# A change to a kernel

A Trainium2 kernel in raw Bass. Each change is traced through the code before it is run; then its result is given, and at the end why.

## The inputs

From the reference program:

~~~python
D_MODEL = 1024
BATCH = 1
SEQ = 256
DEPTH = 1
HEAD_DIM = 64
NSA_HEADS = 8
NSA_GROUPS = 2
NSA_REP = NSA_HEADS // NSA_GROUPS
CMP_BLOCK = 32
CMP_STRIDE = 16
CMP_HIDDEN = 256
SEL_BLOCK = 64
SEL_TOPK = 16
NSA_WINDOW = 512
NSA_QBLOCK = 128
SWA_HEADS = 8
SWA_KV_HEADS = 2
SWA_REP = SWA_HEADS // SWA_KV_HEADS
SWA_WINDOW = 128
SWA_QBLOCK = 128
D_FF = 4 * D_MODEL
NUM_BUCKETS = 32
MAX_DISTANCE = 1024
N_BIAS_HEADS = NSA_HEADS + SWA_HEADS
RMS_EPS = 1e-6
NSA_Q_DIM = NSA_HEADS * HEAD_DIM
NSA_KV_DIM = NSA_GROUPS * HEAD_DIM
SWA_Q_DIM = SWA_HEADS * HEAD_DIM
SWA_KV_DIM = SWA_KV_HEADS * HEAD_DIM
IN_SIZES = (NSA_Q_DIM,) + (NSA_KV_DIM,) * 6 + (3 * NSA_HEADS, SWA_Q_DIM, SWA_KV_DIM, SWA_KV_DIM, D_MODEL, D_MODEL)
IN_DIM = int(sum(IN_SIZES))
IN_OFFSETS = tuple(int(o) for o in np.cumsum(IN_SIZES)[:-1])
DEPTH_2 = 2
N_A_LAYERS = DEPTH_2 // 2
N_B_LAYERS = DEPTH_2 - N_A_LAYERS
POOL_WINDOWS = (2, 4, 8, 16)
N_POOL_GROUPS = len(POOL_WINDOWS)
HEAD_DIM_2 = 128
def setup_inputs(seed=0):
    out = dict(first_inputs(seed))
    for name, value in second_inputs(seed + 1).items():
        if name != "x":
            out[name + "_2"] = value
    return out
def setup_inputs(seed=0):
    import zlib
    import numpy as np
    out = dict(_drawn_inputs(seed))
    spreads = {}
    factors = {'attn_sinks': 6.858, 'kv_norm_2': 4.908, 'k_norm_2': 8.0, 'q_norm_2': 8.0}
    for name, (base, spread) in spreads.items():
        noise = np.random.default_rng([zlib.crc32(name.encode()), seed]).standard_normal(out[name].shape)
        drawn = base * np.exp(spread * noise) if base else spread * noise
        out[name] = jnp.asarray(drawn.astype(out[name].dtype))
    for name, factor in factors.items():
        out[name] = (out[name] * factor).astype(out[name].dtype)
    return out
~~~

## The kernel

This version passes the check below. Parts that the changes do not touch are left out, as marked.

~~~python
from contextlib import ExitStack
import math
import numpy as np
import concourse.bass as bass
from concourse import mybir
F32 = mybir.dt.float32
F32R = mybir.dt.float32r
ALU = mybir.AluOpType
ACT = mybir.ActivationFunctionType
AX = mybir.AxisListType
P = 128
T = 256
D = 1024
KT = D // P
# ... lines 15 to 19 left out
SLOT = 2048
# ... lines 21 to 23 left out
NMOD = 20
# ... lines 25 to 43 left out
MLP_ORDER = [("g", 0, 0), ("g", 0, 1)]
# ... lines 45 to 52 left out
    return sum(32 if m in TWO_LOADS else 16 for m in range(n % 3, n + 1, 3))
PAIR_MODS = [(0, 1), (2, 3), (4, 5), (6, 7), (18, 19), (8, 17), (9, 10), (11, 12), (13, 14), (15, 16)]
# ... lines 55 to 69 left out
PIECES = []
WINDOW = {}
# ... lines 72 to 103 stand in the diff
    if _where[0] in START:
        PIECES_AT[START[_where[0]] + _where[1]] = _r[0]
    else:
        WINDOW[_where] = _r
# ... lines 108 to 161 left out
def build(nc, A, cst_dram, onehot_dram, dmask_dram, band_dram, bias_dram, out):
    with ExitStack() as ctx:
        def sb(name, shape, dt=F32):
            return ctx.enter_context(nc.sbuf_tensor(name, shape, dt))
        def sem(name):
            return ctx.enter_context(nc.semaphore(name))
# ... lines 168 to 173 left out
        acc = sb("acc", [P, 3, SLOT])
        xt = sb("xt", [P, 2, D])
        full = sb("full", [P, KT, T])
        uhi = sb("uhi", [P, KT, T], F32R)
        ulo = sb("ulo", [P, KT, T], F32R)
# ... lines 179 to 184 left out
        vec = sb("vec", [P, 112])
        adab = sb("adab", [P, NMOD * KT])
        mods = sb("mods", [P, NMOD, KT])
        scal = sb("scal", [P, 8, KT])
        st = sb("st", [P, 2, 8])
        csilu = sb("csilu", [P, KT])
        eps = sb("eps", [P, 1])
# ... lines 192 to 197 left out
        bank = [ctx.enter_context(nc.psum_tensor(f"bank{i}", [P, 512], F32)) for i in range(8)]
        def const(name):
            return cst[:, CST[name][0]:CST[name][1]]
        ident, ones = const("ident"), const("ones")
        SA = {"ffn0": 0, "ffn1": 2, "kv": 3, "ffn2": 4, "moba": 5, "ffn3": 6}
# ... lines 203 to 236 left out
        mix_t = cols(mix, 0, 2, D)
        wide_t = cols(wide, 0, 2, D)
        def xs_of(e):
            return mix_t if e else wide_t
        act_g = cols(mix, 0, 2, 256)
        hf2 = cols(mix, 512, 2, 256)
        hf5 = cols(mix, 0, 2, 512)
        full2 = cols(mix, 0, KT, T)
# ... lines 245 to 272 left out
        f_root = sem("f_root")
# ... lines 274 to 276 left out
        lo_done = sem("lo_done")
        pe_done = sem("pe_done")
        ada_used = sem("ada_used")
        ada_sum = sem("ada_sum")
        mods_done = sem("mods_done")
# ... lines 282 to 288 left out
        x_ready = sem("x_ready")
# ... lines 290 to 295 stand in the diff
        u2_hi = sem("u2_hi")
# ... lines 297 to 360 left out
        act_own = sem("act_own")
# ... lines 362 to 377 left out
        def vrow(name):
            return slice(VEC[name], VEC[name] + 8)
# ... lines 380 to 418 left out
        def hidden_bank(name, i, t):
            return bank[t] if i == 0 else bank[4 + t]
        F_END = {1: START["mlp"], 2: START["ffn0"], 3: START["pool"], 4: START["ffn1"], 5: START["kv"],
                 6: START["wq"], 7: START["ffn3"], 8: N_SLOTS}
        F_ROW = {1: 1, 2: 2, 3: 0, 4: 1, 5: 2, 6: 1, 7: 2, 8: 0}
# ... lines 424 to 431 stand in the diff
            else:
                eng.wait_ge(f_ready, 3 * (v - 1) + 2 * t + c + 1)
        @block.sync
        def _(sp):
            def slot(n, view, src):
                if before(n):
                    sp.wait_ge(lo_done, before(n))
# ... lines 439 to 441 left out
            def job(j):
                pair, k = j // KT, j % KT
                rows = slice(k * P, k * P + P)
# ... lines 445 to 597 left out
        def _(pe):
# ... lines 599 to 604 left out
            def u_part(o, n, k, wk, t, start, stop):
                return mm3(o, uhi[:, k, tokens(t)], ulo[:, k, tokens(t)], v4(whi, n)[:, wk, :], v4(wlo, n)[:, wk, :],
                           start, stop)
            def partition_sum(r):
                pair, which, mod, half, at, col = PIECES[r]
                pe.wait_ge(ada_used, KT * (pair + 1))
# ... lines 611 to 617 stand in the diff
                else:
                    ins = nc.tensor.matmul(bank[at][:], ones, a[:, 512 * half:512 * half + 512], start=True, stop=True)
                ins.then_inc(ada_sum, 1)
            def piece(n):
                if n in PIECES_AT:
                    pe.wait_ge(mods_done, PIECES_AT[n])
# ... lines 624 to 667 stand in the diff
                pe.wait_ge(lo_done, n + 1)
# ... lines 669 to 671 left out
                ins.then_inc(pe_done, 1)
# ... lines 673 to 913 left out
            def first_values(i):
                pair = [(u, *units[u]) for u in (2 * i, 2 * i + 1)]
# ... lines 916 to 966 left out
            for q in range(4):
# ... lines 968 to 977 left out
                ins.then_inc(pe_done, 1)
# ... lines 979 to 981 left out
            b = START["mlp"]
            first_chunk(b, 1, [hidden_bank("mlp", 0, t) for t in range(2)])
            for i in range(1, MLP_N):
                o = [hidden_bank("mlp", i, t) for t in range(2)]
                if i == 1:
                    window_taken(1)
                if i > 1:
                    pe.wait_ge(h_full, 2 * i)
                u_slot(b + MLP_AT["g", i, 0], 0, o)
                turn_h(2 * i - 2, i - 1, hf5, 0)
# ... lines 992 to 1001 left out
            def ffn(name, e):
# ... lines 1003 to 1012 left out
                for i in range(1, FFN_N):
                    o = [hidden_bank(name, i, t) for t in range(2)]
                    if i > 1:
                        pe.wait_ge(h_full, 2 * (c0 + i))
                    elif name == "ffn2":
                        pe.wait_ge(k_done, 2)
                    if i == 1 and e in (2, 4):
                        window_taken(e)
                    u_slot(b + FFN_AT["g", i, 0], 0, o)
                    if i == 1 and name == "ffn2":
                        pe.wait_ge(k_done, 4)
                    turn_h(p0 + i - 1, c0 + i - 1, hf2, 0)
# ... lines 1025 to 1038 left out
            def windows(t, c):
                pe.wait_ge(pool_h, 2 * t + c + 1)
                for k in range(4):
                    kk = 4 * c + k
# ... lines 1043 to 1046 left out
                ins.then_inc(u_turned, 1)
            def windows_across():
                pe.wait_ge(x_ready, 12)
                for kk in range(KT):
                    nc.tensor.matmul(bank[2 + kk // 4][:, kk % 4 * P:kk % 4 * P + 16], wide_t[:, 0, kk * P:(kk + 1) * P],
# ... lines 1052 to 1058 stand in the diff
                                      ulo[:, 2 * g + k, tokens(t)], v8(whi, n)[:, 2 * g + k, :],
                                      v8(wlo, n)[:, 2 * g + k, :], k == 0, k == 1)
                    ins.then_inc(pe_done if t and c else f_ready, 1)
            n = START["pool"]
            pe.wait_ge(pool_in, 32)
# ... lines 1064 to 1076 stand in the diff
                for h in range(2):
# ... lines 1078 to 1080 left out
                ins.then_inc(done, 1)
            b = START["kv"]
            first_chunk(b, 5, bank[4:6])
# ... lines 1084 to 1090 stand in the diff
                turn_heads(p, k_t, bank[4 + p], k_turned)
# ... lines 1092 to 1146 left out
        def _(act):
            own = [0]
            def link(ins):
                own[0] += 1
                ins.then_inc(act_own, 1)
                act.wait_ge(act_own, own[0])
            def conv(n):
                if n >= N_SLOTS:
                    return
                act.wait_ge(loaded[ring(n)], filled(n))
                if before(n):
                    act.wait_ge(pe_done, before(n))
                if n in QUERY_SLOTS:
                    for g in range(2):
                        ins = nc.scalar.activation(paired(whi, n, g), grouped(raw, n, g), ACT.Copy)
                else:
                    ins = nc.scalar.activation(whi[:, ring(n), :], raw[:, ring(n), :], ACT.Copy)
                ins.then_inc(hi_done, 1)
            def conv_tiles(n):
                act.wait_ge(loaded[ring(n)], filled(n))
                for k in range(4):
                    nc.scalar.activation(paired_tile(whi, n, k), grouped_tile(raw, n, k),
                                         ACT.Copy).then_inc(hi_done if k == 3 else tile_hi, 1)
            LN_EXP, SILU, GELU = "natural_log_exp_and_others", "silu_and_others", "gelu_apprx_tanh_and_others"
            def cell(t, at):
# ... lines 1172 to 1223 stand in the diff
            act.wait_ge(eps_ready, 1)
# ... lines 1225 to 1228 left out
            nc.scalar.activation(st[:, :, 3], st[:, :, 3], ACT.Exp, scale=-0.5).then_inc(root0, 1)
            def first_high(c):
                for t in range(2):
                    act.wait_ge(u_full, 2 * c + t + 1)
# ... lines 1233 to 1355 left out
            def y_high(c):
                for q in (2 * c, 2 * c + 1):
                    act.wait_ge(y_turned, q + 1)
                    nc.scalar.activation(uhi[:, 2 * q:2 * q + 2, :], bank[4 + q][:], ACT.Copy).then_inc(y_hi, 1)
            act.wait_ge(pe_done, UP + 3)
# ... lines 1361 to 1363 left out
            act.wait_ge(pe_done, UP + 4)
            y_high(1)
# ... lines 1366 to 1372 stand in the diff
                    act.wait_ge(pe_done, PIECE_SLOT[p - 2] + 1)
                nc.scalar.activation(hb(p)[0], bank[6][:], ACT.Copy).then_inc(h_hi, 1)
# ... lines 1375 to 1381 stand in the diff
                if kind == "g" and i > 0:
# ... lines 1383 to 1387 left out
                if at > 0:
# ... lines 1389 to 1395 stand in the diff
                    if (kind, q) == ("g", 0) and i > 0:
                        h_high(p0 + i - 1)
                    if (kind, q) == ("g", 1):
                        act.wait_ge(pe_done, b + at + 1)
# ... lines 1400 to 1408 left out
            for t in range(2):
# ... lines 1410 to 1432 stand in the diff
                    s = slice(h * P, (h + 1) * P)
# ... lines 1434 to 1472 left out
            act.wait_ge(pe_done, b + 4)
# ... lines 1474 to 1479 left out
            act.wait_ge(pe_done, b + 6)
# ... lines 1481 to 1487 stand in the diff
                heads_copy(p, k2, bank[4 + p], k_turned, k_done)
            act.wait_ge(pe_done, b + 8)
            u2_high(1)
            conv(b + 10)
            nc.scalar.preload_act_table_set(SILU)
# ... lines 1493 to 1499 stand in the diff
            q_take(0, 4, [(t, bank[t][:]) for t in range(2)])
# ... lines 1501 to 1505 left out
            act.wait_ge(pe_done, b + 3)
# ... lines 1507 to 1544 left out
            act.wait_ge(s_pv, NU + 8)
# ... lines 1546 to 1552 stand in the diff
            own = [0]
            def link(ins):
                own[0] += 1
                ins.then_inc(dve_own, 1)
                dve.wait_ge(dve_own, own[0])
            def job(j):
                pair, k = j // KT, j % KT
# ... lines 1560 to 1569 left out
            def conv(n):
                if n >= N_SLOTS:
                    return
                dve.wait_ge(hi_done, n + 1)
                if n in QUERY_SLOTS:
                    for g in range(2):
                        ins = nc.vector.tensor_tensor(paired(wlo, n, g), grouped(raw, n, g),
                                                      paired(whi, n, g).bitcast(F32), ALU.subtract)
                else:
                    ins = nc.vector.tensor_tensor(wlo[:, ring(n), :], raw[:, ring(n), :],
                                                  whi[:, ring(n), :].bitcast(F32), ALU.subtract)
                ins.then_inc(lo_done, 1)
                for j in JOBS_AT.get(n, ()):
                    job(j)
            def conv_half(n, half):
                if half == 0:
                    dve.wait_ge(hi_done, n + 1)
                s = slice(SLOT // 2 * half, SLOT // 2 * (half + 1))
                ins = nc.vector.tensor_tensor(wlo[:, ring(n), s], raw[:, ring(n), s], whi[:, ring(n), s].bitcast(F32),
                                              ALU.subtract)
                if half:
                    ins.then_inc(lo_done, 1)
# ... lines 1592 to 1594 left out
            GAIN_OF = {1: ("ffn0", norm_g(0, 0)), 7: ("ffn1", norm_g(0, 2)),
# ... lines 1596 to 1598 left out
            def take_sums(pieces):
# ... lines 1600 to 1606 stand in the diff
                        dve.wait_ge(row_in[f"c{m}"], 16)
                        c = crow[ROW_OF[m]][:, 512 * half:512 * half + 512]
                        nc.vector.scalar_tensor_tensor(out=c, in0=bank[at][:], scalar=0.0 if m == 3 else 1.0, in1=c,
                                                       op0=ALU.add, op1=ALU.add).then_inc(mods_done, 1)
# ... lines 1611 to 1624 stand in the diff
            def take_window(v, parts=(0, 1)):
                take_sums([r for part in parts for r in WINDOW.get((v, part), ())])
            def add_x(v, t, c):
                s = slice(512 * c, 512 * c + 512)
                w = F_WEIGHT[v] if v in F_WEIGHT else st[:, t, 7:8]
                wait_f(dve, v, t, c)
# ... lines 1631 to 1676 stand in the diff
            dve.wait_ge(mix_pre_done, 1)
            dve.wait_ge(root0, 1)
            for c in range(2):
                for t in range(2):
                    s = slice(512 * c, 512 * c + 512)
                    nc.vector.tensor_scalar(wide_t[:, t, s], xt[:, t, s], st[:, t, 3:4], None, ALU.mult).then_inc(u0_ready, 1)
# ... lines 1683 to 1861 left out
            conv(b + 3)
# ... lines 1863 to 1869 stand in the diff
                dve.wait_ge(h_hi, p + 1)
                nc.vector.tensor_tensor(hb(p)[1], bank[6][:], hb(p)[0].bitcast(F32), ALU.subtract).then_inc(h_lo, 1)
            for at, (kind, i, q) in enumerate(MLP_ORDER[:-2]):
# ... lines 1873 to 1877 left out
                take_piece(b + at)
            b = START["ffn0"]
            dve.wait_ge(row_in["mlp_post"], 16)
            turn(2, b, scal[:, SA["ffn0"], :], mods[:, 0, :])
            take_window(2)
            conv(b + 2)
            def gains_on_angles(r):
                dve.wait_ge(rotary_in, 64 * (r + 1))
# ... lines 1886 to 1910 left out
            def pool_input(t):
                dve.wait_ge(pool_root, t + 1)
                for c in range(2):
                    s = slice(512 * c, 512 * c + 512)
                    link(nc.vector.scalar_tensor_tensor(out=wide_t[:, t, s], in0=xt[:, t, s], scalar=st[:, t, 3:4],
                                                        in1=crow[4][:, s], op0=ALU.mult, op1=ALU.mult))
# ... lines 1917 to 1923 stand in the diff
# ... lines 1924 to 1932 left out
# ... lines 1933 to 1944 stand in the diff
            b = START["kv"]
            turn(5, b, scal[:, SA["kv"], :], mods[:, 18, :])
# ... lines 1947 to 1954 stand in the diff
                link(nc.vector.tensor_tensor(dst, src, cos, ALU.mult))
# ... lines 1956 to 1992 left out
# ... lines 1993 to 1999 stand in the diff
                dve.wait_ge(q_taken, t + 1)
# ... lines 2001 to 2050 left out
def kernel(**inputs):
# ... lines 2052 to 2061 left out
    for name, a in tables.items():
        arrays[name] = a
        tabs.append(nc.dram_tensor(name, a.shape, F32, kind="ExternalInput").ap())
# ... lines 2065 to 2069 left out
~~~

## The check

Each version is built for the chip and then run in the instruction-level simulator with its race detector on. The run must end, and the outputs must be finite and agree with the reference within bounds. A version can fail by a data race, a semaphore race, a deadlock, NaN or inf, wrong values, a read of memory that it has not written, or a refusal by the build. The simulator fills memory that was never written with NaN and refuses most reads of bytes that still belong to an earlier tile. The race detector takes semaphore waits and drains, with what follows from them, as order. Queue order serves between TensorE's matmuls and transposes, except in the row-tile case below; on another engine it does not order a compute instruction's write after an earlier compute instruction's read, whatever the distance. It also counts as data races, when nothing orders them, two engines on one PSUM bank and 32-partition quadrant, reads included; two matmuls from different row tiles of one tiling mode into one bank and quadrant; and two Pool instructions in which different Q7 cores both read or both write the same 16 partitions, the cores being counted from each operand's start partition. A wait on an engine's compute instruction covers its earlier compute instructions. Most reads of SBUF or PSUM bytes last written under another tensor's name are refused, padding included.

## Change 1, to the kernel above

~~~diff
--- before.py
+++ after.py
@@ -72,32 +72,35 @@
 PIECES_AT = {}
 PAIR_SUMMED = {}
 def _piece(mod, half, b, col):
-    pair = next(p for p, mods in enumerate(PAIR_MODS) if mod in mods)
-    PIECES.append((pair, PAIR_MODS[pair].index(mod), mod, half, b, col))
+    first = mod[0] if half in ("sum", "turn") else mod
+    pair = next(p for p, mods in enumerate(PAIR_MODS) if first in mods)
+    PIECES.append((pair, PAIR_MODS[pair].index(first), mod, half, b, col))
     PAIR_SUMMED[pair] = len(PIECES)
-for _where, _pieces in (((1, 0), ((0, None, 7, 0), (1, None, 7, 8))),
+for _where, _pieces in (((1, 0), (((0, 1), "sum", 7, 0),)),
+                        (("mlp", 3), (((0, 1), "turn", 7, 0),)),
                         (("mlp", 10), ((2, 0, 7, 0),)),
                         (("mlp", 12), ((2, 1, 7, 0),)),
                         (("mlp", 14), ((3, 0, 7, 0),)),
                         (("mlp", 16), ((3, 1, 7, 0),)),
-                        ((2, 0), ((4, 0, 6, 0), (4, 1, 7, 0))),
-                        ((2, 1), ((5, 0, 4, 0), (5, 1, 5, 0))),
-                        (("ffn0", 3), ((6, None, 7, 0),)),
-                        (("ffn0", 5), ((7, None, 7, 0),)),
-                        ((3, 0), ((18, None, 7, 0),)),
-                        ((3, 1), ((19, None, 7, 8),)),
+                        ((2, 0), ((4, 0, 6, 0), (4, 1, 7, 0), (5, 0, 4, 0), (5, 1, 5, 0))),
+                        (("ffn0", 3), (((6, 7), "sum", 7, 0),)),
+                        (("ffn0", 5), (((6, 7), "turn", 7, 0),)),
+                        (("ffn0", 20), (((18, 19), "sum", 7, 0),)),
+                        (("ffn0", 22), (((18, 19), "turn", 7, 0),)),
                         ((4, 0), ((8, 0, 4, 0),)),
                         ((4, 1), ((8, 1, 5, 0),)),
                         (("ffn1", 3), ((17, 0, 7, 0),)),
                         (("ffn1", 5), ((17, 1, 7, 0),)),
-                        ((5, 0), ((9, None, 7, 0),)),
-                        ((5, 1), ((10, None, 7, 8),)),
-                        (("ffn2", 4), ((11, 0, 7, 0),)),
-                        (("ffn2", 6), ((11, 1, 7, 0),)),
-                        (("ffn2", 8), ((12, None, 7, 0),)),
-                        ((6, 0), ((13, None, 7, 0),)),
-                        ((6, 1), ((15, None, 6, 0), (14, 0, 4, 0), (14, 1, 5, 0))),
-                        (("wq", 2), ((16, None, 7, 0),))):
+                        (("ffn1", 20), (((9, 10), "sum", 7, 0),)),
+                        (("ffn1", 22), (((9, 10), "turn", 7, 0),)),
+                        ((5, 0), ((11, 0, 7, 0), (11, 1, 6, 0))),
+                        (("ffn2", 4), (((12,), "sum", 7, 0),)),
+                        (("ffn2", 6), (((12,), "turn", 7, 0),)),
+                        (("ffn2", 20), (((13,), "sum", 7, 0),)),
+                        (("ffn2", 22), (((13,), "turn", 7, 0),)),
+                        ((6, 0), ((14, 0, 4, 0), (14, 1, 5, 0))),
+                        ((6, 1), (((15, 16), "sum", 6, 0),)),
+                        (("wq", 2), (((15, 16), "turn", 7, 0),))):
     _r = range(len(PIECES), len(PIECES) + len(_pieces))
     for _args in _pieces:
         _piece(*_args)
@@ -290,6 +293,7 @@
         u0_ready = sem("u0_ready")
         u_turned = sem("u_turned")
         u_full = sem("u_full")
+        u_made = sem("u_made")
         u_hi = sem("u_hi")
         u_lo = sem("u_lo")
         u2_full = sem("u2_full")
@@ -424,8 +428,19 @@
         F_WEIGHT = {3: 0.5, 4: 1.0, 5: 0.5, 6: 0.5, 7: 1.0, 8: 0.5}
         def f_bank(v, t, c):
             return bank[(4 if v == 7 else 0) + 2 * t + c]
-        def turned(e):
-            return e - (e > 3)
+        TURNS = {0: 0, 1: 4, 2: 12, 3: 20, 4: 24, 5: 32, 6: 40, 7: 48}
+        SCALED = {2: 4, 4: 7, 5: 10, 6: 13, 7: 16}
+        MADE = {1: 0, 2: 4, 4: 8, 5: 12, 6: 16, 7: 20}
+        UNITS = [(t, 4 * c + 2 * h) for c in range(2) for t in range(2) for h in range(2)]
+        def unit_bank(e, i):
+            t, k = UNITS[i]
+            if e == 5:
+                return bank[k // 2][:, t * T:(t + 1) * T]
+            even0, even, odd = (4, 6, 5) if e == 1 else (0, 3, 2)
+            return bank[odd if i % 2 else even if i else even0][:, 0:T]
+        def unit_u(buf, i):
+            t, k = UNITS[i]
+            return buf[:, k:k + 2, t * P:(t + 1) * P]
         def wait_f(eng, v, t, c):
             if t == 1 and c == 1:
                 eng.wait_ge(pe_done, F_END[v])
@@ -611,7 +626,18 @@
                 if r == 0:
                     pe.wait_ge(cst_rest, 16)
                 a = acc[:, pair % 2, which * D:(which + 1) * D]
-                if half is None:
+                if half == "sum":
+                    for c in range(2 * len(mod)):
+                        ins = nc.tensor.matmul(bank[at][32 * c:32 * c + 32, :], ones[:, 0:32],
+                                               acc[:, pair % 2, which * D + 512 * c:which * D + 512 * c + 512], start=True,
+                                               stop=True, skip_group_check=True)
+                elif half == "turn":
+                    pe.wait_ge(mods_done, r)
+                    n = 64 * len(mod)
+                    for j in range(4):
+                        ins = nc.tensor.transpose(bank[at][:, j * P:j * P + n], acc[0:n, pair % 2, j * P:(j + 1) * P],
+                                                  ident[0:n, 0:n])
+                elif half is None:
                     for j in range(KT):
                         ins = nc.tensor.matmul(bank[at][:, col + j:col + j + 64], a[:, j * P:(j + 1) * P], ones[:, 0:64],
                                                start=True, stop=True)
@@ -624,44 +650,78 @@
                     partition_sum(PIECES_AT[n])
             def window(v, part):
                 for r in WINDOW.get((v, part), ()):
-                    if v != 4 and r and r == WINDOW.get((v, 0), WINDOW[v, part])[0]:
+                    if r and r == WINDOW[v, 0][0]:
                         pe.wait_ge(mods_done, r)
                     partition_sum(r)
             def window_taken(v):
                 pe.wait_ge(mods_done, max(WINDOW[w][-1] for w in WINDOW if w[0] == v) + 1)
-            def turn_u(e, t):
-                for c in range(2):
-                    pe.wait_ge(u0_ready, 4 * turned(e) + 2 * t + c + 1)
-                    for k in range(4):
-                        ins = nc.tensor.transpose(bank[2 * t + c][:, k * P:(k + 1) * P],
-                                                  xs_of(e)[:, t, 512 * c + k * P:512 * c + (k + 1) * P], ident)
-                    ins.then_inc(u_turned, 1)
+            def turn_unit(e, i):
+                t, kk = UNITS[i]
+                c = kk // 4
+                if e == 1:
+                    pe.wait_ge(x_ready, 2 * t + c + 1)
+                elif t == 0:
+                    pe.wait_ge(u0_ready, SCALED[e] + 1)
+                    pe.wait_ge(x_ready, 4 * (e - 1) + 2 + i)
+                else:
+                    pe.wait_ge(u0_ready, SCALED[e] + 2 + c)
+                for k in range(2):
+                    to, s = unit_bank(e, i)[:, k * P:(k + 1) * P], slice((kk + k) * P, (kk + k + 1) * P)
+                    if e == 1:
+                        ins = nc.tensor.transpose(to, xt[:, t, s], ident)
+                    elif t == 0:
+                        ins = nc.tensor.matmul(to, xt[:, 0, s], mix_t[:, 0, 0:P], start=True, stop=True)
+                    else:
+                        ins = nc.tensor.transpose(to, mix_t[:, t, s], ident)
+                ins.then_inc(u_turned, 1)
             def keep_busy(count, o):
                 for _ in range(count):
                     nc.tensor.transpose(o[:, 0:P], ident, ident)
+            BUSY = {1: (0, 8), 2: (3, 0), 4: (0, 4), 5: (0, 4), 6: (0, 0), 7: (8, 4)}
             def first_chunk(n, e, o):
+                before_turn, behind = BUSY[e]
+                spare = bank[1] if e == 7 else bank[7] if e == 5 else bank[6]
+                def part(t, q, k):
+                    return u_part(o[t][:], n + q, 4 * q + k, k, t, q == 0 and k == 0, q == 1 and k == 3)
                 window(e, 0)
-                if e == 2:
-                    keep_busy(18, bank[5])
-                turn_u(e, 0)
+                keep_busy(before_turn, bank[3] if e == 2 else spare)
+                turn_unit(e, 0)
+                turn_unit(e, 1)
                 window(e, 1)
-                if e == 1:
-                    keep_busy(10, bank[6])
-                if e == 4:
-                    pe.wait_ge(x_ready, 16)
-                    keep_busy(8, bank[3])
-                if e in (5, 7):
-                    keep_busy(10 if e == 5 else 14, bank[3 if e == 7 else 6])
-                for t in range(2):
-                    for q in range(2):
-                        pe.wait_ge(lo_done, n + q + 1)
-                        pe.wait_ge(u_lo, 4 * e + 2 * t + q + 1)
-                        for k in range(4):
-                            ins = u_part(o[t][:], n + q, 4 * q + k, k, t, q == 0 and k == 0, q == 1 and k == 3)
-                        if t == 1:
-                            ins.then_inc(pe_done, 1)
-                        if t == 0 and q == 0:
-                            turn_u(e, 1)
+                keep_busy(behind, spare)
+                first = TURNS[e] + 1
+                pe.wait_ge(lo_done, n + 1)
+                pe.wait_ge(u_lo, first)
+                part(0, 0, 0)
+                part(0, 0, 1)
+                pe.wait_ge(u_lo, first + 1)
+                part(0, 0, 2)
+                turn_unit(e, 2)
+                turn_unit(e, 3)
+                part(0, 0, 3)
+                pe.wait_ge(u_lo, first + 2)
+                part(1, 0, 0)
+                part(1, 0, 1)
+                turn_unit(e, 4)
+                pe.wait_ge(u_lo, first + 3)
+                part(1, 0, 2)
+                turn_unit(e, 5)
+                part(1, 0, 3).then_inc(pe_done, 1)
+                pe.wait_ge(lo_done, n + 2)
+                pe.wait_ge(u_lo, first + 4)
+                part(0, 1, 0)
+                part(0, 1, 1)
+                turn_unit(e, 6)
+                pe.wait_ge(u_lo, first + 5)
+                part(0, 1, 2)
+                turn_unit(e, 7)
+                part(0, 1, 3)
+                pe.wait_ge(u_lo, first + 6)
+                part(1, 1, 0)
+                part(1, 1, 1)
+                pe.wait_ge(u_lo, first + 7)
+                part(1, 1, 2)
+                part(1, 1, 3).then_inc(pe_done, 1)
                 piece(n)
                 piece(n + 1)
             def u_slot(n, q, o):
@@ -1052,7 +1112,7 @@
                                      band[:, kk // 2, P:144], start=kk % 4 == 0, stop=False, skip_group_check=True)
             def pooled(t):
                 for c in range(2):
-                    pe.wait_ge(u_lo, 12 + 2 * t + c + 1)
+                    pe.wait_ge(u_lo, TURNS[3] + 2 * t + c + 1)
                     for g in (2 * c, 2 * c + 1):
                         for k in range(2):
                             ins = mm3(bank[2 * t + c][:, (g % 2) * T:(g % 2 + 1) * T], uhi[:, 2 * g + k, tokens(t)],
@@ -1064,13 +1124,13 @@
             keep_busy(16, bank[7])
             windows(0, 0)
             windows(0, 1)
-            window(3, 0)
+            keep_busy(16, bank[7])
             pe.wait_ge(lo_done, n + 1)
             pooled(0)
             windows_across()
             windows(1, 0)
             windows(1, 1)
-            window(3, 1)
+            keep_busy(14, bank[7])
             pooled(1)
             ffn("ffn1", 4)
             def turn_heads(p, src, o, done):
@@ -1084,7 +1144,7 @@
             window_taken(5)
             u_slot(b + 2, 0, bank[6:8])
             u_slot(b + 3, 1, bank[6:8])
-            pe.wait_ge(u2_full, 4)
+            pe.wait_ge(u2_full, 2)
             u_slot(b + 4, 0, bank[0:2])
             pe.wait_ge(k_rotated, 2)
             for p in (0, 1):
@@ -1172,52 +1232,103 @@
                 return st[:, t, at:at + 1]
             def square(src, junk, t, at):
                 return nc.scalar.activation(junk, src, ACT.Square, accum_out=cell(t, at))
+            def mean_half(t, at):
+                own[0] += 1
+                nc.scalar.activation(cell(t, at + 2), cell(t, at), ACT.Identity, bias=eps[:],
+                                     scale=1.0 / D).then_inc(act_own, 1)
             def root(t, at):
-                link(nc.scalar.activation(cell(t, at + 2), cell(t, at), ACT.Identity, bias=eps[:], scale=1.0 / D))
                 link(nc.scalar.activation(cell(t, at + 3), cell(t, at + 1), ACT.Ln, bias=cell(t, at + 2), scale=1.0 / D))
                 return nc.scalar.activation(cell(t, at + 3), cell(t, at + 3), ACT.Exp, scale=-0.5)
             def half_of(buf, t, c):
                 return buf[:, t, 512 * c:512 * c + 512]
-            def norm(v, t, parts=(0, 1)):
-                for c in parts:
-                    if v:
-                        act.wait_ge(x_ready, 4 * (v - 1) + 2 * t + c + 1)
-                    link(square(half_of(xt, t, c), half_of(xs_of(v), t, c), t, c))
-                if 1 not in parts:
-                    return
-                link(root(t, 0))
-                for c in range(2):
-                    nc.scalar.activation(half_of(xs_of(v), t, c), half_of(xt, t, c), ACT.Copy,
-                                         scale=cell(t, 3)).then_inc(u0_ready, 1)
-            def post(v):
-                for t in range(2):
-                    for c in range(2):
-                        wait_f(act, v, t, c)
-                        link(square(f_bank(v, t, c)[:], half_of(mix_t, t, c), t, 4 + c))
+            def squares(v, t, c):
+                act.wait_ge(x_ready, 4 * (v - 1) + 2 * t + c + 1)
+                link(square(half_of(xt, t, c), half_of(mix_t, t, c), t, c))
+                if c == 0:
+                    mean_half(t, 0)
+            def post_half(v, t, c):
+                wait_f(act, v, t, c)
+                link(square(f_bank(v, t, c)[:], half_of(mix_t, t, c), t, 4 + c))
+                if c == 0:
+                    mean_half(t, 4)
+                else:
                     root(t, 4).then_inc(f_root, 1)
-            def u_high(e, t):
-                for c in range(2):
-                    act.wait_ge(u_full, 4 * turned(e) + 2 * t + c + 1)
-                    s = slice(4 * c, 4 * c + 4)
-                    nc.scalar.activation(uhi[:, s, t * P:(t + 1) * P], full[:, s, t * P:(t + 1) * P],
-                                         ACT.Copy).then_inc(u_hi, 1)
-            def turn(v, n, normed=False, silu=False):
-                if v != 1:
-                    conv(n + 1)
-                if normed:
-                    post(v)
-                norm(v, 0)
-                if v != 1:
-                    norm(v, 1, parts=(0,))
-                u_high(v, 0)
-                if v == 1:
-                    conv(n + 1)
-                    norm(v, 1, parts=(0,))
-                norm(v, 1, parts=(1,))
+            def full_unit(e, i, g, shift):
+                act.wait_ge(u_turned, TURNS[e] + i + 1)
+                t, kk = UNITS[i]
+                for k in range(2):
+                    o, at = unit_bank(e, i)[:, k * P:(k + 1) * P], slice(kk + k, kk + k + 1)
+                    to = full[:, kk + k, t * P:(t + 1) * P]
+                    if shift is None:
+                        ins = nc.scalar.activation(to, o, ACT.Copy, scale=g[:, at])
+                    else:
+                        ins = nc.scalar.activation(to, o, ACT.Identity, bias=shift[:, at], scale=g[:, at])
+                link(ins)
+            def high_unit(e, i):
+                if i % 2:
+                    act.wait_ge(u_made, MADE[e] + i // 2 + 1)
+                nc.scalar.activation(unit_u(uhi, i), unit_u(full, i), ACT.Copy).then_inc(u_hi, 1)
+            def scaled(c):
+                nc.scalar.activation(half_of(mix_t, 1, c), half_of(xt, 1, c), ACT.Copy, scale=cell(1, 3)).then_inc(u0_ready, 1)
+            def normed_u(v, g, shift, silu=False):
+                squares(v, 0, 0)
+                squares(v, 0, 1)
+                link(root(0, 0))
+                nc.scalar.activation(mix_t[:, 0, 0:P], ident, ACT.Copy, scale=cell(0, 3)).then_inc(u0_ready, 1)
+                squares(v, 1, 0)
+                full_unit(v, 0, g, shift)
+                high_unit(v, 0)
+                squares(v, 1, 1)
+                high_unit(v, 1)
+                link(root(1, 0))
+                scaled(0)
+                full_unit(v, 2, g, shift)
+                high_unit(v, 2)
+                high_unit(v, 3)
+                scaled(1)
                 if silu:
                     nc.scalar.preload_act_table_set(SILU)
-                u_high(v, 1)
+                full_unit(v, 4, g, shift)
+                high_unit(v, 4)
+                high_unit(v, 5)
+                full_unit(v, 6, g, shift)
+                high_unit(v, 6)
+                high_unit(v, 7)
+            def turn(v, n, g, shift, normed=False, silu=False):
+                conv(n + 1)
+                if normed:
+                    for t in range(2):
+                        for c in range(2):
+                            post_half(v, t, c)
+                normed_u(v, g, shift, silu)
                 conv(n + 2)
+            def turn_plain(n, g):
+                post_half(1, 0, 0)
+                post_half(1, 0, 1)
+                post_half(1, 1, 0)
+                post_half(1, 1, 1)
+                full_unit(1, 0, g, None)
+                high_unit(1, 0)
+                high_unit(1, 1)
+                conv(n + 1)
+                full_unit(1, 2, g, None)
+                high_unit(1, 2)
+                high_unit(1, 3)
+                squares(1, 0, 0)
+                squares(1, 0, 1)
+                full_unit(1, 4, g, None)
+                high_unit(1, 4)
+                high_unit(1, 5)
+                conv(n + 2)
+                full_unit(1, 6, g, None)
+                high_unit(1, 6)
+                high_unit(1, 7)
+                squares(1, 1, 0)
+                squares(1, 1, 1)
+                for t in range(2):
+                    link(root(t, 0))
+            def norm_gain(name):
+                return scal[:, SA[name], :]
             for n, (dst, src) in enumerate(const_loads()):
                 act.dma_start(dst, src).then_inc(consts_in if n else mix_pre_in, 16)
             nc.scalar.preload_act_table_set(LN_EXP)
@@ -1366,7 +1477,7 @@
             conv(b + 2)
             conv(b + 3)
             conv(b + 4)
-            turn(1, b + 4, normed=True)
+            turn_plain(b + 4, vec[:, vrow("mlp_pre")])
             def h_high(p):
                 act.wait_ge(h_turned, p + 1)
                 if p >= 2:
@@ -1375,7 +1486,7 @@
             def take_hidden(i):
                 act.wait_ge(pe_done, START["mlp"] + MLP_AT["g", i, 1] + 1)
                 for t in range(2):
-                    link(nc.scalar.activation(hf5[:, t, :], hidden_bank("mlp", i, t)[:], ACT.Relu))
+                    link(nc.scalar.activation(hf5[:, t, :], hidden_bank("mlp", i, t)[:], ACT.Relu, scale=cell(t, 3)))
                     nc.scalar.activation(hf5[:, t, :], hf5[:, t, :], ACT.Square).then_inc(h_full, 1)
             b = START["mlp"]
             for at, (kind, i, q) in enumerate(MLP_ORDER[:-2]):
@@ -1389,7 +1500,7 @@
                     conv(b + at + 3)
                 elif at == 0:
                     conv(b + 3)
-            turn(2, b + len(MLP_ORDER), normed=True, silu=True)
+            turn(2, b + len(MLP_ORDER), norm_gain("ffn0"), mods[:, 0, :], normed=True, silu=True)
             def ffn(name):
                 b, p0, c0 = START[name], PIECE0[name], CHUNK0[name]
                 for at, (kind, i, q) in enumerate(FFN_ORDER[:-2]):
@@ -1410,23 +1521,20 @@
                 for c in range(2):
                     act.wait_ge(x_ready, 8 + 2 * t + c + 1)
                     link(square(half_of(xt, t, c), half_of(mix_t, t, c), t, c))
+                    if c == 0:
+                        mean_half(t, 0)
                 root(t, 0).then_inc(pool_root, 1)
                 if t == 1:
                     conv(n + 2)
                 for c in range(2):
-                    act.wait_ge(u_turned, 12 + 2 * t + c + 1)
+                    act.wait_ge(u_turned, TURNS[3] + 2 * t + c + 1)
                     nc.scalar.activation(uhi[:, 4 * c:4 * c + 4, t * P:(t + 1) * P],
                                          bank[2 * t + c][:].rearrange("p (k n) -> p k n", k=4), ACT.Copy).then_inc(u_hi, 1)
-            norm(4, 0)
-            norm(4, 1, parts=(0,))
-            u_high(4, 0)
-            norm(4, 1, parts=(1,))
-            nc.scalar.preload_act_table_set(SILU)
-            u_high(4, 1)
+            normed_u(4, norm_gain("ffn1"), mods[:, 6, :], silu=True)
             conv(n + 3)
             ffn("ffn1")
             b = START["kv"]
-            turn(5, b)
+            turn(5, b, norm_gain("kv"), mods[:, 18, :])
             def k_part(c, t):
                 src, dst = bank[4 + 2 * c + t], k_t[:, t, 512 * c:512 * c + 512]
                 for h in range(4):
@@ -1481,7 +1589,7 @@
             take_v(0)
             conv(b + 8)
             act.wait_ge(pe_done, b + 7)
-            act.wait_ge(u2_full, 4)
+            act.wait_ge(u2_full, 2)
             u2_high(0)
             conv(b + 9)
             for p in (2, 3):
@@ -1493,7 +1601,7 @@
             take_v(1)
             ffn("ffn2")
             b = START["wq"]
-            turn(6, b)
+            turn(6, b, norm_gain("moba"), mods[:, 12, :])
             conv(b + 3)
             act.wait_ge(pe_done, b + 2)
             act.wait_ge(ada_used, N_JOBS)
@@ -1546,7 +1654,7 @@
             o_high(uhi[:, 6:8, :], bank[3][:])
             for i in range(5, 9):
                 conv(b + i)
-            turn(7, b + 8, silu=True)
+            turn(7, b + 8, norm_gain("ffn3"), mods[:, 15, :], silu=True)
             ffn("ffn3")
         @block.vector
         def _(dve):
@@ -1600,7 +1708,17 @@
                 dve.wait_ge(ada_sum, pieces[-1] + 1)
                 for r in pieces:
                     pair, which, m, half, at, col = PIECES[r]
-                    if half is None:
+                    if half == "sum":
+                        n = 64 * len(m)
+                        nc.vector.tensor_copy(acc[0:n, pair % 2, 0:512], bank[at][0:n, :]).then_inc(mods_done, 1)
+                    elif half == "turn":
+                        rows = bank[at][:].rearrange("p (j c x) -> p c j x", j=4, c=4)
+                        for i, mm in enumerate(m):
+                            ins = nc.vector.tensor_tensor(mods[:, mm, :].rearrange("p (c j) -> p c j", c=2),
+                                                          rows[:, 2 * i:2 * i + 2, :, 0],
+                                                          adab[:, KT * mm:KT * mm + KT].rearrange("p (c j) -> p c j", c=2), ALU.add)
+                        ins.then_inc(mods_done, 1)
+                    elif half is None:
                         nc.vector.tensor_tensor(mods[:, m, :], bank[at][:, col:col + KT], adab[:, KT * m:KT * m + KT],
                                                 ALU.add).then_inc(mods_done, 1)
                     else:
@@ -1611,14 +1729,17 @@
                 dve.wait_ge(mods_done, pieces[-1] + 1)
                 for r in pieces:
                     m, half = PIECES[r][2:4]
+                    if half == "sum":
+                        continue
                     if m == 4:
                         dve.wait_ge(pool_in, 32)
                         c = slice(512 * half, 512 * half + 512)
                         link(nc.vector.tensor_tensor(crow[4][:, c], crow[4][:, c], pool_g[:, c], ALU.mult))
-                    if m in GAIN_OF:
-                        name, g = GAIN_OF[m]
-                        link(nc.vector.scalar_tensor_tensor(out=scal[:, SA[name], :], in0=mods[:, m, :], scalar=1.0,
-                                                            in1=g, op0=ALU.add, op1=ALU.mult))
+                    for mm in m if half == "turn" else (m,):
+                        if mm in GAIN_OF:
+                            name, g = GAIN_OF[mm]
+                            link(nc.vector.scalar_tensor_tensor(out=scal[:, SA[name], :], in0=mods[:, mm, :], scalar=1.0,
+                                                                in1=g, op0=ALU.add, op1=ALU.mult))
             def take_piece(n):
                 if n in PIECES_AT:
                     take_sums([PIECES_AT[n]])
@@ -1631,46 +1752,73 @@
                 link(nc.vector.scalar_tensor_tensor(out=mix_t[:, t, s], in0=f_bank(v, t, c)[:], scalar=w,
                                                     in1=crow[F_ROW[v]][:, s], op0=ALU.mult, op1=ALU.mult))
                 nc.vector.tensor_tensor(xt[:, t, s], xt[:, t, s], mix_t[:, t, s], ALU.add).then_inc(x_ready, 1)
-            def affine(dst, t, c, g, shift, done):
+            def full_unit(e, i, g, shift, tiles=(0, 1)):
+                t, kk = UNITS[i]
+                dve.wait_ge(u_turned, TURNS[e] + i + 1)
                 if shift is None:
-                    s = slice(4 * c, 4 * c + 4)
-                    nc.vector.tensor_tensor(dst[:, s, t * P:(t + 1) * P],
-                                            bank[2 * t + c][:].rearrange("p (k n) -> p k n", k=4),
-                                            g[:, s].unsqueeze(2).to_broadcast([P, 4, P]), ALU.mult).then_inc(done, 1)
+                    nc.vector.tensor_tensor(unit_u(full, i), unit_bank(e, i).rearrange("p (k n) -> p k n", k=2),
+                                            g[:, kk:kk + 2].unsqueeze(2).to_broadcast([P, 2, P]), ALU.mult).then_inc(u_made, 1)
                     return
-                for k in range(4):
-                    kk = 4 * c + k
-                    ins = nc.vector.tensor_scalar(dst[:, kk, t * P:(t + 1) * P], bank[2 * t + c][:, k * P:(k + 1) * P],
-                                                  g[:, kk:kk + 1], shift[:, kk:kk + 1], ALU.mult, ALU.add)
-                ins.then_inc(done, 1)
-            def make_full(e, t, g, shift):
-                for c in range(2):
-                    dve.wait_ge(u_turned, 4 * e + 2 * t + c + 1)
-                    affine(full, t, c, g, shift, u_full)
-            def u_low(e, t):
-                for c in range(2):
-                    dve.wait_ge(u_hi, 4 * e + 2 * t + c + 1)
-                    s = slice(4 * c, 4 * c + 4)
-                    nc.vector.tensor_tensor(ulo[:, s, t * P:(t + 1) * P], full[:, s, t * P:(t + 1) * P],
-                                            uhi[:, s, t * P:(t + 1) * P].bitcast(F32), ALU.subtract).then_inc(u_lo, 1)
+                for k in tiles:
+                    at = slice(kk + k, kk + k + 1)
+                    ins = nc.vector.tensor_scalar(full[:, kk + k, t * P:(t + 1) * P], unit_bank(e, i)[:, k * P:(k + 1) * P],
+                                                  g[:, at], shift[:, at], ALU.mult, ALU.add)
+                if tiles[-1] == 1:
+                    ins.then_inc(u_made, 1)
+            def low_unit(e, i):
+                dve.wait_ge(u_hi, TURNS[e] + i + 1)
+                nc.vector.tensor_tensor(unit_u(ulo, i), unit_u(full, i), unit_u(uhi, i).bitcast(F32),
+                                        ALU.subtract).then_inc(u_lo, 1)
             def add_all(v):
                 for t in range(2):
                     if v not in F_WEIGHT:
                         dve.wait_ge(f_root, 2 * (v - 1) + t + 1)
                     for c in range(2):
                         add_x(v, t, c)
+            def made_u(v, n, g, shift, early):
+                full_unit(v, 1, g, shift, (0,))
+                low_unit(v, 0)
+                full_unit(v, 1, g, shift, (1,))
+                low_unit(v, 1)
+                if not early:
+                    conv_half(n + 1, 0)
+                full_unit(v, 3, g, shift)
+                low_unit(v, 2)
+                low_unit(v, 3)
+                if not early:
+                    conv_half(n + 1, 1)
+                full_unit(v, 5, g, shift)
+                low_unit(v, 4)
+                low_unit(v, 5)
+                full_unit(v, 7, g, shift)
+                low_unit(v, 6)
+                low_unit(v, 7)
             def turn(v, n, g, shift):
                 if v == 2:
                     conv(n + 1)
                 add_all(v)
-                if v == 6:
-                    take_window(6, parts=(0,))
-                make_full(v, 0, g, shift)
-                u_low(v, 0)
-                if v != 2:
-                    conv(n + 1)
-                make_full(v, 1, g, shift)
-                u_low(v, 1)
+                made_u(v, n, g, shift, v == 2)
+            def turn_plain(n, g):
+                dve.wait_ge(f_root, 1)
+                add_x(1, 0, 0)
+                add_x(1, 0, 1)
+                full_unit(1, 1, g, None)
+                low_unit(1, 0)
+                low_unit(1, 1)
+                dve.wait_ge(f_root, 2)
+                add_x(1, 1, 0)
+                conv_half(n + 1, 0)
+                full_unit(1, 3, g, None)
+                low_unit(1, 2)
+                low_unit(1, 3)
+                conv_half(n + 1, 1)
+                full_unit(1, 5, g, None)
+                low_unit(1, 4)
+                low_unit(1, 5)
+                add_x(1, 1, 1)
+                full_unit(1, 7, g, None)
+                low_unit(1, 6)
+                low_unit(1, 7)
             nc.vector.memset(eps[:], EPS).then_inc(eps_ready, 1)
             dve.wait_ge(mix_pre_t, 1)
             nc.vector.tensor_copy(vec[:, 0:8], bank[7][:, 384:392]).then_inc(mix_pre_done, 1)
@@ -1863,7 +2011,7 @@
             conv(b + 4)
             b = START["mlp"]
             dve.wait_ge(row_in["mix_post"], 16)
-            turn(1, b, vec[:, vrow("mlp_pre")], None)
+            turn_plain(b, vec[:, vrow("mlp_pre")])
             take_window(1)
             conv(b + 2)
             def h_low(p):
@@ -1917,7 +2065,7 @@
                     nc.vector.tensor_tensor(wide_t[:, t, s], wide_t[:, t, s], crow[3][:, s], ALU.add).then_inc(pool_h, 1)
             def pool_low(t):
                 for c in range(2):
-                    dve.wait_ge(u_hi, 12 + 2 * t + c + 1)
+                    dve.wait_ge(u_hi, TURNS[3] + 2 * t + c + 1)
                     s = slice(4 * c, 4 * c + 4)
                     nc.vector.tensor_tensor(ulo[:, s, t * P:(t + 1) * P], bank[2 * t + c][:].rearrange("p (k n) -> p k n", k=4),
                                             uhi[:, s, t * P:(t + 1) * P].bitcast(F32), ALU.subtract).then_inc(u_lo, 1)
@@ -1933,12 +2081,7 @@
             add_half(4, 0)
             pool_low(1)
             add_half(4, 1)
-            make_full(4, 0, scal[:, SA["ffn1"], :], mods[:, 6, :])
-            u_low(4, 0)
-            conv(n + 2)
-            make_full(4, 1, scal[:, SA["ffn1"], :], mods[:, 6, :])
-            u_low(4, 1)
-            take_window(3)
+            made_u(4, n + 1, scal[:, SA["ffn1"], :], mods[:, 6, :], False)
             take_window(4)
             conv(n + 3)
             ffn("ffn1")
@@ -1947,8 +2090,11 @@
             take_window(5)
             conv(b + 2)
             for t in range(2):
-                for c in range(2):
-                    affine(full2, t, c, scal[:, SA["ffn2"], :], mods[:, 9, :], u2_full)
+                for k in range(KT):
+                    ins = nc.vector.tensor_scalar(full2[:, k, t * P:(t + 1) * P],
+                                                  bank[k // 2][:, t * T + k % 2 * P:t * T + (k % 2 + 1) * P],
+                                                  scal[:, SA["ffn2"], k:k + 1], mods[:, 9, k:k + 1], ALU.mult, ALU.add)
+                ins.then_inc(u2_full, 1)
             def rotate(dst, src, turned, cos, sin):
                 nc.vector.tensor_tensor(turned[..., 0:64], src[..., 64:P], sin[..., 0:64], ALU.mult)
                 link(nc.vector.tensor_tensor(turned[..., 64:P], src[..., 0:64], sin[..., 64:P], ALU.mult))
@@ -1993,7 +2139,7 @@
             ffn("ffn2")
             b = START["wq"]
             turn(6, b, scal[:, SA["moba"], :], mods[:, 12, :])
-            take_window(6, parts=(1,))
+            take_window(6)
             conv(b + 2)
             conv(b + 3)
             for t in range(2):
~~~

### Trace

1. The diff in order.
- `_piece` and the pieces table: new "sum" and "turn" kinds, with `mods_done` and `ada_sum` numbering following them.
- Semaphore `u_made` is added.
- `TURNS`, `SCALED`, `MADE`, `UNITS`, `unit_bank` and `unit_u` are added, and `turned` goes.
- PE `partition_sum`: 32-column sums into `bank[at]`, then transposes of `acc`.
- PE `turn_unit` and `first_chunk`: eight units, waiting on `x_ready`, `u0_ready`, `u_lo`, `lo_done`.
- Pool `u_lo` and `u_turned` bases; `u2_full` goes from 4 to 2.
- ACT: `mean_half`, `squares`, `post_half`, `full_unit`, `high_unit`, `normed_u`, `turn_plain`; `scale=cell(t, 3)` in the MLP Relu.
- DVE: `take_sums`, gains, `full_unit`, `low_unit`, `made_u`, `turn_plain`, `full2` in 16 instructions.

2. Sum and turn pieces. For `((0, 1), "sum", 7, 0)`, c runs 0..3 and writes bank 7 partitions 32c..32c+31 from acc columns 512c..512c+511. Every matmul has K=128, so all share one row tile, and each covers its own quadrant. DVE copies rows 0..127 into `acc[.., 0:512]` after `ada_sum`. Could this destroy an unsummed half? For `(12,)`, pair 7, `which` is 1, and the overwritten columns belong to mod 11, summed at `(5, 0)`. For `(13,)` the columns are mod 13's own, already summed, and mod 14 lies from column 1024 on. No loss. The turn waits `mods_done >= r`, which is the copy. The column after transposition is j*128 + 32*row group; `"p (j c x) -> p c j x"` with x=0 picks mod i, half c, chunk j, and so k = 4c + j. This matches `mods`.

3. Do the new slots such as `("ffn0", 20)` come too early for `ada_used`? `JOBS_AT` is left out, so this stays undecided.

4. `UNITS` expands to (0,0), (0,2), (1,0), (1,2), (0,4), (0,6), (1,4), (1,6). Tile t=0 is therefore units 0, 1, 4, 5.

5. Chunk e=1. `turn_unit` waits `x_ready, 2 * t + c + 1`: units 0, 1 wait 1; units 2, 3 wait 3; units 4, 5 wait 2; units 6, 7 wait 4. DVE `turn_plain` gives 1 and 2 first. It then makes unit 1 and lows 0, 1, gives 3, makes units 3 and 5 with lows 2..5, and gives 4. Could 4 depend on unit 6? `add_x(1, 1, 1)` follows `low_unit(1, 5)`, which needs `u_hi` of unit 5, and PE turns unit 5 before unit 6. `conv_half(n + 1, 0)` needs ACT's `conv(n + 1)`, issued after `high_unit(1, 1)`, which needs only `u_made` 1. No cycle.
PSUM: the units use banks 4, 5, 6 and the outputs banks 0, 1. The first part waits `u_lo` 5, behind both `add_x(1, 0, *)` and behind ACT's squares of all four banks. Closed.

6. ACT statistics. `mean_half` has no wait of its own but raises `own`. In both `post_half` and `squares` the c=1 square goes through `link`, whose wait counts the mean too, before `root` reads `cell(t, at + 2)`. The pool form has the same shape. The MLP Relu's scale is cell 3, whose root is linked in `turn_plain`; a positive factor commutes with Relu. Closed.

7. Chunk e=2, first trip through the normed branch:
`elif t == 0:` `pe.wait_ge(u0_ready, SCALED[e] + 1)` and `pe.wait_ge(x_ready, 4 * (e - 1) + 2 + i)`.
`u0_ready` starts with 4 from the first norm; SCALED[2]=4, so the scaled identity brings 5. That is satisfiable.
`x_ready`: chunk 1 ended at 4, and `add_all(2)` brings 5, 6, 7, 8. Unit 0 waits 4+2+0 = 6, the two t=0 halves. Unit 1 waits 7, which also frees bank 2, `f_bank(2, 1, 0)`. Both are satisfiable.

8. Units 4 and 5 of e=2 are also t=0. Unit 4 waits 4+2+4 = 10 and unit 5 waits 11. Can `x_ready` reach 10 here? The printed increment is in `add_x`, four times per v. ACT's `squares` waits `4 * (v - 1) + 2 * t + c + 1`, at most 8 for v=2. The pool waits `8 + 2 * t + c + 1`, so values 9..12 belong to v=3, and `windows_across` waits 12 as the end of v=3. Extra increments hidden in omitted lines would contradict these bases. So 8 is the most available, and 9 and 10 come from `add_x` for v=3.

9. Who could supply v=3? DVE issues `turn(2, ...)`: `add_all(2)`, then `made_u`. It does lows 0..3 and reaches `full_unit(v, 5, ...)`, which waits `u_turned >= TURNS[2] + 5 + 1` = 18. PE has turned units 0..3, so `u_turned` is 12+4 = 16. PE waits in `turn_unit(e, 4)`, between `part(1, 0, 1)` and the transposes' increment. DVE therefore never reaches the v=3 adds, which also need the results of ffn0. ACT stops in `full_unit(2, 4, ...)` at `u_turned >= 17`. All three are blocked, and no schedule frees them.

10. Later trips repeat it: e=4 unit 4 waits 18 with 16 available; e=7 unit 4 waits 30 with 28 available.

11. Other normed counts. `SCALED` steps by 3 per normed turn (identity and two halves): 4, 7, 10, 13, 16. `MADE` steps by 4, matching DVE's four odd units. `TURNS` steps by 8 except the pool's 4, from 20 to 24. `u2_full` gets two increments, one per t, against waits of 2. All consistent.

12. Weighing. The printed piece sums, the e=1 pipeline and the statistics close, while the job timing rests on unseen lines. The certain fault is `4 * (e - 1) + 2 + i` at i=4: PE needs `x_ready` 10 at the ffn0 turn while DVE can only have given 8 and itself waits for PE's unit 5. The forecast is a deadlock at the first chunk of ffn0.

Verdict before the run: it deadlocks (chance of passing: 3 in 100).

### Result

The version failed with a data race.

~~~text
PsumBankConflict: PSUM bank conflict (core 0): Activation READ(bank3) and the earlier PE WRITE(bank3) both use PSUM bank 3, partitions 0-31, and nothing orders them: the earlier instruction is PE instruction #2131 and engine Activation is only synchronized with PE instructions through #2124.
Prior Instruction I-3201 :  PE Matmult out=[dt.float32@bank3_set:[[512, 128], [1, 128]]] in=[dt.float32@cst_set:[[1056, 128], [1, 128]], dt.float32@cst_set:[[1056, 128], [1, 128]]] start_tensor_calc=True stop_tensor_calc=True is_transpose=True tile_size=(128, 128) tile_position=(0, 0) 
Current Instruction I-8501 : ACT Activation wait:S[pe_done]>=60 out=[dt.float32@mix_set+1536:[[2048, 128], [1, 512]], dt.float32@st_set+13:[[16, 128], [1, 1]]] in=[dt.float32@bank3_set:[[512, 128], [1, 512]], 0, 1, 0] func=ActivationFunctionType.Square  update:S[act_own]++1
~~~

## Trying a fix

The message sets PE write #2131, an identity transpose (both inputs `cst_set`) into bank 3, against ACT's `Square` read of bank 3 after `pe_done` 60; ACT has covered PE only through #2124. For e=2, `first_chunk` runs `window(e, 0)`, then `keep_busy(3, bank[3])`, before any wait of `turn_unit`. Bank 3 is `f_bank(2, 1, 1)`, which `post_half` and `add_x` still need. The change's `bank[3] if e == 2` set it off. Bank 5 fits only before the window, since piece (5, 1) now fills it there.

Same slip at e=5: `spare` is bank 7, holding untaken piece (11, 0). Bank 5, the later `o[1]`, is free.

Step 8's deadlock is also real, but later: units 4 and 5 may wait for 4 new counts at most.

~~~diff
--- before.py
+++ after.py
@@ -663,5 +663,5 @@
                 elif t == 0:
                     pe.wait_ge(u0_ready, SCALED[e] + 1)
-                    pe.wait_ge(x_ready, 4 * (e - 1) + 2 + i)
+                    pe.wait_ge(x_ready, 4 * (e - 1) + min(2 + i, 4))
                 else:
                     pe.wait_ge(u0_ready, SCALED[e] + 2 + c)
@@ -681,9 +681,9 @@
             def first_chunk(n, e, o):
                 before_turn, behind = BUSY[e]
-                spare = bank[1] if e == 7 else bank[7] if e == 5 else bank[6]
+                spare = bank[1] if e == 7 else bank[5] if e in (2, 5) else bank[6]
                 def part(t, q, k):
                     return u_part(o[t][:], n + q, 4 * q + k, k, t, q == 0 and k == 0, q == 1 and k == 3)
+                keep_busy(before_turn, spare)
                 window(e, 0)
-                keep_busy(before_turn, bank[3] if e == 2 else spare)
                 turn_unit(e, 0)
                 turn_unit(e, 1)
~~~

The e=2 filler leaves the F banks and precedes the sum that claims bank 5; its last hidden reader is likely behind the `h_full` waits. At e=5 the filler writes bank 5 before `part(1, 0, 0)` restarts it. Units 4 and 5 now wait for 8 at e=2, which `add_all(2)` reaches. The main risk is a later fault resting on unseen lines, such as the pool's bank 7 filler against the `("ffn0", 22)` piece or the job timing. Passing is somewhat likelier than not. Chance of passing: 64 in 100.

The patched version passed the check.

The pass confirms that the three edits together remove the reported conflict and let the run end; neither the e=5 bank nor the `min` was tested alone, and the patched version was not run on a chip. The patch cures the fault. It gives up the filler's place between the window's sums and the first units at e=2. That bank 5's last hidden reader precedes the filler rests partly on left-out lines.

## Why change 1 failed

The deciding rule is in the check: accesses by two engines to one PSUM bank and quadrant need an order, reads included. The PSUM page of the Trainium skill agrees: a simultaneous TensorE write and ScalarE read collide. Before the change the filler used `bank[5]`, outside the F banks, and piece (5, 1) came later, in `(2, 1)`. A chip would be exposed too: even without overlap in time, an early transpose destroys columns 0 to 127 of the result (not run).

The trace in hindsight. No step visited `keep_busy(before_turn, ...)`. Step 1 left `BUSY` out of its list, and step 7 began chunk e=2 at `turn_unit`, although the filler precedes it. Listing PE's instructions between the last `pe_done` of v=2 and the first `x_ready` wait, and comparing their banks with `f_bank(2, t, c)`, would have shown the unguarded write. The same list at e=5, carried on to the first `u_lo` wait and set against the pieces table, would have shown a filler over a sum not yet taken.

The arithmetic of steps 8 to 10 holds. That deadlock follows from the printed counts, but PE's unit 0 already waits for `u0_ready` 5, which ACT gives only after the `Square` that raised the message, so the first run did not reach it; the patched version does not have it. Step 12 was false in ranking it as the first fault met, and in closing the printed piece sums, since the e=5 filler would have overwritten piece (11, 0) before `take_window(5)`. Step 11 misses one step of `TURNS`, the 4 from 0 to 4; that slip decides nothing.

To carry over. When a change moves filler matmuls or transposes to another PSUM bank, list that bank's last reads and writes on ScalarE and VectorE, and find a PE wait that covers them before the filler. Check also that the bank holds no result still to be read. A deadlock that can be reached only after both accesses of a race is not the fault that the run reports first.
